# A change to a kernel

A Trainium2 kernel in raw Bass. Each change is traced through the code before it is run; then its result is given, and at the end why.

## The inputs

From the reference program:

~~~python
D_MODEL = 1024
BATCH = 1
SEQ = 512
DEPTH = 1
GRID_W = 64
CTX_LEN = 256
MLA_HEADS = 8
QK_NOPE = 64
QK_ROPE = 32
QK_DIM = QK_NOPE + QK_ROPE
V_DIM = 64
Q_LORA = 384
KV_LORA = 256
ROPE_THETA = 10000.0
Q_BLOCK = 128
F_GROUPS = 4
F_GROUP_DIM = 128
D_F = F_GROUPS * F_GROUP_DIM
OFF_Q = 0
OFF_KV = OFF_Q + Q_LORA
OFF_KPE = OFF_KV + KV_LORA
OFF_F = OFF_KPE + QK_ROPE
OFF_GA = OFF_F + D_F
OFF_GB = OFF_GA + D_MODEL
N_IN = OFF_GB + D_MODEL
N_EXPERTS = 16
D_EXPERT = 512
CAPACITY_FACTOR = 2
EPS = 1e-6
LRU_HEADS = 16
LRU_HEAD_DIM = 64
D_LRU = LRU_HEADS * LRU_HEAD_DIM
SC_GROUPS = 8
SC_GROUP_DIM = 64
D_SC = SC_GROUPS * SC_GROUP_DIM
D_MIX = D_LRU + D_SC
D_IN = 2 * D_LRU + 3 * D_SC
LRU_CONV_WIDTH = 4
SC_CONV_WIDTH = 3
RG_C = 8.0
D_FF = 3 * D_MODEL
FFN_CONV_WIDTH = 3
_drawn_inputs = setup_inputs
def setup_inputs(seed=0):
    out = dict(first_inputs(seed))
    for name, value in second_inputs(seed + 1).items():
        if name != "x":
            out[name + "_2"] = value
    return out
def setup_inputs(seed=0):
    import zlib
    import numpy as np
    out = dict(_drawn_inputs(seed))
    spreads = {}
    factors = {'ctx': 5.746,
     'c_ctx': 4.001,
     'b_mod': 3.425,
     'norm1_g': 8.0,
     'q_a_norm_g': 8.0,
     'kv_a_norm_g': 8.0,
     'w_q_up': 3.367,
     'q_norm_g': 8.0,
     'k_norm_g': 8.0,
     'norm2_g': 7.982,
     'norm1_g_2': 3.651,
     'lru_ba_2': 64.0,
     'lru_bx_2': 64.0,
     'norm2_g_2': 22.408,
     'final_g_2': 7.484,
     'lru_conv_b_2': 8.0}
    for name, (base, spread) in spreads.items():
        noise = np.random.default_rng([zlib.crc32(name.encode()), seed]).standard_normal(out[name].shape)
        drawn = base * np.exp(spread * noise) if base else spread * noise
        out[name] = __import__('jax').numpy.asarray(drawn.astype(out[name].dtype))
    for name, factor in factors.items():
        out[name] = (out[name] * factor).astype(out[name].dtype)
    return out
~~~

## The kernel

This version passes the check below. Parts that the changes do not touch are left out, as marked.

~~~python
import concourse.bass as bass
from concourse import mybir
from contextlib import ExitStack
F32 = mybir.dt.float32
F32R = mybir.dt.float32r
I32 = mybir.dt.int32
U32 = mybir.dt.uint32
ALU = mybir.AluOpType
ACT = mybir.ActivationFunctionType
AX = mybir.AxisListType
P = 128
T = 512
TC = 256
TK = T + TC
D = 1024
KD = D // P
EPS = 1e-6
H = 8
QK = 96
# ... lines 20 to 22 left out
QL = 384 // P
KL = 256 // P
NF = 512 // P
TT = T // P
# ... lines 27 to 37 left out
CH = 2048
NRAW = 4
NHL = 3
NEX = 17
EX_CHUNKS = 12
SECTIONS = [("s1", 19, True), ("mod_b", 16, False), ("wo", 2, True), ("w_out", 4, True),
# ... lines 44 to 51 stand in the diff
def cq_block(j, k):
    return S1_QKV + k // 4 * 32 * B + (j * 4 + k % 4) * B
# ... lines 54 to 71 left out
        self.at = {}
    def add(self, *name):
        assert name not in self.at, name
        self.at[name] = len(self.at)
# ... lines 76 to 79 left out
class Plan:
    def __init__(self):
        self.tiles = Order()
        self.bank, self.freed, self.prev = [], [], []
# ... lines 84 to 92 left out
    def add(self, *name, by="dve", raw=(), split=(), bank=None):
        t = len(self.tiles)
        self.tiles.add(*name)
        b = self.banks[(t - self.start) % self.nb] if bank is None else bank
        self.bank.append(b)
        if isinstance(by, str):
            self.counts[by] += 1
            by = (by, self.counts[by])
        self.freed.append(by)
        self.prev.append(self.owner.get(b))
        self.owner[b] = t
        for c in raw:
            self.last_user["raw", c] = t
        for c in split:
            self.last_user["split", c] = t
    def freed_count(self, t):
        return self.freed[t][1]
def section_start(name, split_only):
    n = 0
    for s, k, split in SECTIONS:
        if s == name:
# ... lines 114 to 120 stand in the diff
        nonlocal ns, nr
        out.append((split, ns if split else nr))
        ns, nr = ns + split, nr + (not split)
    for name, k, split in SECTIONS:
# ... lines 125 to 132 left out
CHUNKS = raw_chunks()
RAW_OF_RAW = [n for n, (s, _) in enumerate(CHUNKS) if not s]
RAW_OF_SPLIT = [n for n, (s, _) in enumerate(CHUNKS) if s]
# ... lines 136 to 141 stand in the diff
EX_SLOT = EX_W[2:] + [10, 11, 12, 13, 15, 16, 14] + EX_RAW + EX_W[:2]
EX_FIRST = [11, 12, 13, 14, 15, 16, 0, 1, 2, 3, 4, 5, 6, 7]
# ... lines 144 to 147 left out
def blocks(base, first, count, width=B):
    return range(base + first // CH, base + (first + count * width - 1) // CH + 1)
def split_steps():
# ... lines 151 to 159 left out
    for j in range(KL):
# ... lines 161 to 172 stand in the diff
        o.add("q", h)
# ... lines 174 to 192 left out
SPLITS = split_steps()
# ... lines 194 to 212 left out
def make_plan():
    p = Plan()
    s1 = SPLIT0["s1"]
# ... lines 216 to 233 left out
    for g in range(NF):
        p.add("f", g, by=("lo_done", SPLITS["f", g] + 1), split=blocks(s1, S1_F + g * 8 * B, 8 if g < NF - 1 else 12))
# ... lines 236 to 248 stand in the diff
                  split=[c for k in range(QL) for c in blocks(s1, q_block(half, k), 1, QW)])
    p.phase(6)
    for j in range(KD):
# ... lines 252 to 261 stand in the diff
        p.add("v", t, by="act", split=blocks(s1, S1_V, 8), bank=6 + t % 2)
# ... lines 263 to 265 left out
        p.add("qT", h, by=("lo_done", SPLITS["q", h] + 1), bank=5)
# ... lines 267 to 281 stand in the diff
            if k == SUMS_AFTER and h >= 2 and h % 2 == 0:
# ... lines 283 to 298 left out
    for t, half in X_TOK[:2]:
        p.add("x_tok", t, half, by="act")
    p.add("aff_t", bank=7)
    for t, half in X_TOK[2:]:
# ... lines 303 to 336 left out
        for half in range(2):
# ... lines 338 to 374 left out
PLAN = make_plan()
TILE = PLAN.tiles
LAST = PLAN.last_user
NSPLIT = len(RAW_OF_SPLIT)
def split_due(c):
    due = [LAST["split", c - NHL] + 1] if c >= NHL else [(TILE["rows", 0], TILE["rows", 1], TILE["rows", 1] + 1)[c]]
    if c >= SPLIT0["w_in_2"]:
        due.append(TILE["gate_e", PAIRS - 1] + 1)
    if c == LAST_SPLIT + 1:
        due.append(TILE["combine", PAIRS - 1, 0] + 1)
    if c == LAST_SPLIT + 2:
        due.append(TILE["combine", PAIRS - 1, KD - 1] + 1)
    if SPLIT0["wo"] <= c < SPLIT0["w_in_2"]:
        due.append(TILE["sT", min(1 + 2 * (c - SPLIT0["wo"]), H - 1), 5])
# ... lines 389 to 393 left out
def build(nc, stream, cols_d, x_d, ctx_d, router_d, wab_d, rope_t_d, dftc_d, ident_d, iota_d, c_rows_d, xt_d, out):
    with ExitStack() as ctx:
        base = 16512
        def at(name, kb, shape, dt=F32):
            return nc.alloc_sbuf_tensor_at(name, shape, dt, offset=base + int(kb * 1024))
        def sem(name):
            return ctx.enter_context(nc.semaphore(name))
        raw = at("raw", 0, [P, NRAW, CH])
# ... lines 402 to 404 left out
        R = 80
# ... lines 406 to 414 left out
        def part(off, n):
# ... lines 416 to 442 left out
        ckv_hi = at("ckv_hi", R + 92, [P, KL, TK], F32R)
# ... lines 444 to 451 stand in the diff
        w_kpe = at("w_kpe", R + 107, [P, KD, 2, ROPE], F32R)
        rope_t = at("rope_t", R + 111.75, [P, 2 * TT + 4, ROPE])
        rope_k = at("rope_k", R + 115, [P, 2 * TT, ROPE])
        k_raw = at("k_raw", R + 116, [P, KT, ROPE])
# ... lines 456 to 467 stand in the diff
        sqs_k = at("sqs_k", R + 108, [P, 2, T])
# ... lines 469 to 476 left out
        q_lo = [at("q_lo0", R + 20, [QK + 1, T], F32R), at("q_lo1", R + 102, [QK + 1, T], F32R)]
        k_hi = [at("k_hi0", R + 22, [QK + 1, TK], F32R), at("k_hi1", R + 86, [QK + 1, TK], F32R)]
        k_lo = [at("k_lo0", R + 25, [QK + 1, TK], F32R), at("k_lo1", R + 89, [QK + 1, TK], F32R)]
# ... lines 480 to 557 left out
        raw_full = [sem(f"raw_full{i}") for i in range(NRAW)]
# ... lines 559 to 564 left out
        w_lo_done = sem("w_lo_done")
# ... lines 566 to 568 left out
        tile_full = sem("tile_full")
        freed_act = sem("freed_act")
        freed_dve = sem("freed_dve")
        hi_done = sem("hi_done")
        lo_done = sem("lo_done")
# ... lines 574 to 591 left out
        rows_copied = sem("rows_copied")
        cols_done = sem("cols_done")
        pre_done = sem("pre_done")
        act_seq = sem("act_seq")
# ... lines 596 to 602 stand in the diff
        ksq_done = sem("ksq_done")
        ksum_done = sem("ksum_done")
        ktok_done = sem("ktok_done")
        mx_done = sem("mx_done")
        o_full = sem("o_full")
        v_done = sem("v_done")
        resid_done = sem("resid_done")
# ... lines 610 to 613 left out
        ids_done = sem("ids_done")
# ... lines 615 to 620 left out
        logit_max = sem("logit_max")
# ... lines 622 to 628 left out
        act_done = sem("act_done")
        act_t_done = sem("act_t_done")
        conv_done = sem("conv_done")
# ... lines 632 to 650 left out
        lru_i_done = sem("lru_i_done")
# ... lines 652 to 658 stand in the diff
        block = ctx.enter_context(nc.Block())
        def col(name, j=0, n=1):
            return cols[:, COLS[name] + j:COLS[name] + j + n]
        def bank(*name):
            return psum[:, PLAN.bank[TILE[name]], :]
        s1_kpe = SPLIT0["s1"] + S1_KPE // CH, S1_KPE % CH
        def full(eng, *name):
            eng.wait_ge(tile_full, TILE[name] + 1)
        @block.sync
        def _(sp):
            sp.dma_start(cols[:], cols_d).then_inc(cols_in, 16)
            def load(n, slot):
                sp.dma_start(raw[:, slot, :], stream[n, :, :]).then_inc(raw_full[slot], 16)
# ... lines 672 to 693 left out
            def refill(n):
                split, k = CHUNKS[n - NRAW]
# ... lines 696 to 708 left out
                    sp.wait_ge(tile_full, LAST["split", LAST_SPLIT - NHL + (i - NRAW) // 2] + 1)
# ... lines 710 to 739 left out
        def _(pool):
# ... lines 741 to 750 left out
            def lo(c, slot, raw_slot):
                pool.wait_ge(w_hi_done, c + 1)
                if LAST_SPLIT <= c < LAST_SPLIT + NHL:
                    pool.wait_ge(ex_used, last_in(4 + NHL + slot) + 1)
                if c == LAST_SPLIT + 1:
                    pool.wait_ge(lo_done, SPLITS["g", KD - 1] + 1)
                    w = slice(0, CH // 2)
                    nc.gpsimd.tensor_tensor(w_lo[:, slot, w], raw[:, raw_slot, w], w_hi[:, slot, w].bitcast(F32),
                                            ALU.subtract).then_inc(w_lo_half, 1)
                    w = slice(CH // 2, CH)
                    nc.gpsimd.tensor_tensor(w_lo[:, slot, w], raw[:, raw_slot, w], w_hi[:, slot, w].bitcast(F32),
                                            ALU.subtract).then_inc(w_lo_done, 1)
                    return
                w = slice(0, CH // 2)
                nc.gpsimd.tensor_tensor(w_lo[:, slot, w], raw[:, raw_slot, w], w_hi[:, slot, w].bitcast(F32), ALU.subtract)
                w = slice(CH // 2, CH)
                nc.gpsimd.tensor_tensor(w_lo[:, slot, w], raw[:, raw_slot, w], w_hi[:, slot, w].bitcast(F32),
                                        ALU.subtract).then_inc(w_lo_done, 1)
            def gather_tokens():
                pool.wait_ge(xt_in, 16 * len(X_TOK))
                for i in range(PAIRS):
# ... lines 772 to 774 left out
                    nc.gpsimd.indirect_dma_start(
                        out=xg[:, i % 2, :], out_offset=None, in_=xt_d,
                        in_offset=bass.IndirectOffsetOnAxis(ap=ids[:, i:i + 1], axis=0)).then_inc(gathered[i % 2], 16)
            def add_probs(h):
                if h >= 2:
                    pool.wait_ge(tile_full, TILE["sums", h // 2 - 1] + 1)
                acc = psums[h % 2]
                for k in range(1, KT if h < H - 1 else KT - 1):
                    pool.wait_ge(freed_act, PLAN.freed_count(TILE["sT", h, k]))
# ... lines 784 to 787 left out
            for c in range(1, NSPLIT):
                if SPLIT0["wo"] <= c <= SPLIT0["wo"] + NHL:
                    add_probs(2 * (c - SPLIT0["wo"]))
                    add_probs(2 * (c - SPLIT0["wo"]) + 1)
                    if c > SPLIT0["wo"]:
                        pool.wait_ge(att_done, c - SPLIT0["wo"])
# ... lines 794 to 799 stand in the diff
            seen = [0]
            def open_tile(*name):
                t = TILE[name]
                prev = PLAN.prev[t]
                if prev is not None:
                    pe.wait_ge(freeing[PLAN.freed[prev][0]], PLAN.freed_count(prev))
                return psum[:, PLAN.bank[t], :]
            def weights(base, off, width):
                c, o = base + off // CH, off % CH
                assert o + width <= CH
                if c == 0 and seen[0] == 0 and o + width <= CH // 2:
                    if o == 0:
                        pe.wait_ge(w_lo_first, 1)
                    return w_hi[:, 0, o:o + width], w_lo[:, 0, o:o + width]
                if c == LAST_SPLIT + 1 and o + width <= CH // 2:
                    if o == 0:
                        pe.wait_ge(w_lo_half, 1)
                elif c + 1 > seen[0]:
                    pe.wait_ge(w_lo_done, c + 1)
                    seen[0] = c + 1
                return w_hi[:, c % NHL, o:o + width], w_lo[:, c % NHL, o:o + width]
            def mm3(o, w, x, start, stop):
                mm(o, w[0], x[0], start=start, stop=False)
                mm(o, w[0], x[1], start=False, stop=False)
                return mm(o, w[1], x[0], start=False, stop=stop)
            def done(ins):
                ins.then_inc(tile_full, 1)
# ... lines 827 to 831 left out
                o = open_tile("rows", g)
# ... lines 833 to 955 left out
            def latent_columns(k):
# ... lines 957 to 959 left out
                for t in range(2 * k, min(2 * k + 2, TT + KT)):
                    src, at_ = (sq_q, t) if t < TT else (sq_kv, t - TT)
# ... lines 962 to 968 left out
            pe.wait_ge(freed_act, PLAN.freed_count(TILE["kpe", 1]))
# ... lines 970 to 973 left out
            open_tile("ssq_c")
# ... lines 975 to 1000 stand in the diff
                    tok = slice(t * P, t * P + P)
                    for k in range(QL):
                        last = mm3(o[:, 0:QW], (cq_hi[:, k, tok], cq_lo[:, k, tok]), weights(s1, q_block(half, k), QW),
                                   k == 0, k == QL - 1)
                    done(last)
            for j in range(KD):
# ... lines 1007 to 1023 stand in the diff
                    last = mm3(o, (ckv_hi[:, k, tok], ckv_lo[:, k, tok]), weights(s1, off + k * T, T),
# ... lines 1025 to 1027 left out
                token_rows(open_tile("uk", t), t, S1_K)
            for t in range(KT):
                token_rows(open_tile("v", t), t, S1_V)
            def head_t(h):
                for s in range(2):
                    o = open_tile("kT", h, s)
                    for i, t in enumerate(range(0, TT) if s == 0 else range(TT, KT)):
                        pe.wait_ge(ktok_done, t + 1)
# ... lines 1036 to 1038 left out
                pe.wait_ge(qtok_done, (h // HH + 1) * TT)
# ... lines 1040 to 1043 left out
            def max_tile(h, q, s):
                b = h % 2
                o = open_tile("mx", h, q, s)
                pe.wait_ge(hi_done, SPLITS["q", h] + 1)
                done(mm(o[:, 0:KH], q_hi[b][0:QK, q * P:(q + 1) * P], k_hi[b][0:QK, s * KH:(s + 1) * KH],
                        start=True, stop=True))
            def max_pair(h, q):
                for s in range(2):
                    max_tile(h, q, s)
            def max_row(h):
                o = open_tile("mx_row", h)
                pe.wait_ge(mx_done, h + 1)
# ... lines 1056 to 1069 stand in the diff
                for s in range(2):
                    last = mm(psum[s * VD:s * VD + VD, 6 + h % 2, :], v[:, k + s, h * VD:h * VD + VD], probs[k + s][:],
# ... lines 1072 to 1074 left out
            def prob_sums(j):
# ... lines 1076 to 1078 left out
                if tail:
# ... lines 1080 to 1082 left out
                    done(mm(o[VD:P, :], ones[:, 0:VD], psums[1][:], start=False, stop=True))
                    return
# ... lines 1085 to 1091 stand in the diff
                    o = open_tile("sT", h, k)
                    if k == 0:
                        pe.wait_ge(lo_done, SPLITS["q", h] + 1)
                        pe.wait_ge(freed_act, PLAN.freed_count(TILE["mx_row", h]))
                    tok = slice(k * P, k * P + P)
# ... lines 1097 to 1451 left out
            def token_tile(n):
# ... lines 1453 to 1463 left out
                for k in range(4):
                    w, tok, j = slice(k * P, (k + 1) * P), slice(t * P, (t + 1) * P), half * 4 + k
# ... lines 1466 to 1470 left out
            def half_columns(s):
                tok = slice(s * FH, s * FH + FH)
# ... lines 1473 to 1492 left out
        def _(act):
            A = nc.scalar.activation
            nsplit = [0]
            def split_weights(t):
                while 0 < nsplit[0] < NSPLIT and SPLIT_DUE[nsplit[0]] <= t:
                    c = nsplit[0]
                    n = RAW_OF_SPLIT[c]
# ... lines 1500 to 1505 stand in the diff
                    nsplit[0] += 1
            def take(*name):
                split_weights(TILE[name])
                full(act, *name)
                return bank(*name)
            def hi(dst, src, **kw):
                A(dst, src, ACT.Identity if "bias" in kw else ACT.Copy, **kw).then_inc(hi_done, 1)
# ... lines 1513 to 1557 left out
            def square(dst, src):
                A(dst, src, ACT.Square).then_inc(sq_done, 1)
# ... lines 1560 to 1569 left out
            A(k_rows[:, 0:T], take("kpe", 0)[0:2 * ROPE, :], ACT.Copy).then_inc(freed_act, 1)
# ... lines 1571 to 1574 left out
            A(k_rows[:, T:TK], take("kpe", 1)[0:2 * ROPE, 0:TC], ACT.Copy).then_inc(freed_act, 1)
            for g in range(NF):
                hi(f_hi[:, g, :], take("f", g))
# ... lines 1578 to 1598 stand in the diff
                for t in range(TT):
# ... lines 1600 to 1604 left out
            for j in range(KD):
                A(ga[:, j, :], take("ga", j), ACT.Sigmoid).then_inc(freed_act, 1)
# ... lines 1607 to 1614 stand in the diff
                    act.wait_ge(ksum_done, t - 1)
                A(sqs_k[:, t % 2, :], o, ACT.Square).then_inc(ksq_done, 1)
            for t in range(KT):
                A(v[:, t, :], take("v", t), ACT.Copy, scale=rcol[:, TT + t:TT + t + 1]).then_inc(freed_act, 1)
# ... lines 1619 to 1627 left out
            def max_row(h):
                A(q_hi[h % 2][QK:QK + 1, :], take("mx_row", h)[0:1, :], ACT.Copy, scale=-1.0).then_inc(freed_act, 1)
            def output(h):
                act.wait_ge(o_full, h + 1)
                r0 = (h % 2) * VD
                A(att[r0:r0 + VD, h // 2, :], psum[VD - r0:2 * VD - r0, 6 + h % 2, :], ACT.Copy).then_inc(o_raw, 1)
            def output_sums(j):
# ... lines 1635 to 1637 left out
                A(rs_first[:], o[:, 0:FH], ACT.Copy)
# ... lines 1639 to 1646 stand in the diff
                if h + 1 < H:
                    for part in range(3):
                        head_hi(h + 1, part)
                for k in range(KT):
# ... lines 1651 to 1653 left out
                    A(probs[k][:], o, ACT.Exp, scale=QK ** -0.5).then_inc(freed_act, 1)
# ... lines 1655 to 1674 left out
            def residual_squares(names, buf, base, slots=2, part=None, acc=None):
                for j in range(KD):
# ... lines 1677 to 1681 left out
                    if acc is None:
                        dst = buf[:, j, :]
# ... lines 1684 to 1861 left out
        def _(dve):
            V = nc.vector
            n = [0]
            def link(ins):
                n[0] += 1
                ins.then_inc(dve_seq, 1)
                dve.wait_ge(dve_seq, n[0])
            def pre_(ins):
                ins.then_inc(pre_done, 1)
            def lo(dst, src, hi_part, *name):
                dve.wait_ge(hi_done, SPLITS[name] + 1)
                return V.tensor_tensor(dst, src, hi_part.bitcast(F32), ALU.subtract)
            def take(*name):
                full(dve, *name)
                return bank(*name)
# ... lines 1877 to 1909 left out
            def norm(count, mk_pre, mk_lo, first=0):
# ... lines 1911 to 1915 left out
            def mk0(src, a, r, w):
                def f(j):
# ... lines 1918 to 1921 left out
                    dst = first_pre if w == "h" and j == 0 else pre[:, j % 2, 0:src.shape[2]]
# ... lines 1923 to 1925 left out
            def lo0(dst, hi_t, i, w, width):
                def f(j):
                    dve.wait_ge(hi_done, SPLITS[w, j] + 1)
                    src = first_pre if w == "h" and j == 0 else pre[:, j % 2, 0:width]
# ... lines 1930 to 1942 left out
            inverse_norms(take("ssq_cc"), 2, [(0, 2, 1.0 / D)])
# ... lines 1944 to 1949 stand in the diff
                                       op1=ALU.subtract).then_inc(lo_done, 1)
            sums = [0]
            def latent_sum(dst, src, squares):
                dve.wait_ge(sq_done, 5 + squares)
                V.tensor_tensor(dst, dst, src, ALU.add).then_inc(latent_sums, 1)
# ... lines 1955 to 1963 left out
            dve.wait_ge(hi_done, SPLITS["ckv_c", KL - 1] + 1)
# ... lines 1965 to 1976 left out
            def rotary_keys():
# ... lines 1978 to 1980 left out
                dve.wait_ge(kr_done, 1)
# ... lines 1982 to 1987 left out
                src, sin = view(k_raw[:, 0:TT, :]), view(rope_k[:, TT:2 * TT, :])
# ... lines 1989 to 1997 left out
            evac_lo(f_lo[:, 2, :], f_hi[:, 2, :], "f", 2)
            inverse_norms(take("ssq_c"), 10, [(0, 4, 1.0 / (QL * P)), (4, 6, 1.0 / (KL * P))])
# ... lines 2000 to 2020 stand in the diff
                for t in range(TT):
# ... lines 2022 to 2036 left out
            def q_rows(half):
                if half == 1:
                    full(dve, "uq", 1, TT - 1)
                for t in range(TT):
# ... lines 2041 to 2043 left out
                    dst = q_tok[half][:, t, :, :]
                    sin = rope_t[:, TT + t, :].rearrange("p (a f c) -> p a f c", a=2, f=2)
# ... lines 2046 to 2054 left out
                    V.tensor_tensor(dst[:, :, NOPE:QK], dst[:, :, NOPE:QK], r.to_broadcast([P, HH, ROPE]), ALU.mult)\
                        .then_inc(qtok_done, 1)
            for half in range(2):
# ... lines 2058 to 2076 stand in the diff
                    .then_inc(ksum_done, 1)
            dve.wait_ge(ksum_done, KT)
            link(V.tensor_tensor(ks_v[:], ks_v[:], r2[:, TT:TT + KT].unsqueeze(2).to_broadcast([P, KT, H]), ALU.mult))
            link(V.tensor_tensor(ks_v[:], ks_v[:], kpe_s.unsqueeze(2).to_broadcast([P, KT, H]), ALU.add))
            link(V.tensor_scalar(ks_v[:], ks_v[:], 1.0 / QK, EPS, ALU.mult, ALU.add))
# ... lines 2082 to 2085 left out
            for t in range(KT):
                r = r_k[:, t, :].unsqueeze(2)
                V.tensor_tensor(k_tok[t][:, :, 0:NOPE], bank("uk", t).rearrange("p (h d) -> p h d", h=H),
                                r_nope[:, t, :].unsqueeze(2).to_broadcast([P, H, NOPE]), ALU.mult)
                V.tensor_tensor(k_tok[t][:, :, NOPE:QK], kr_tok[:, t, :].unsqueeze(1).to_broadcast([P, H, ROPE]),
                                r.to_broadcast([P, H, ROPE]), ALU.mult).then_inc(ktok_done, 1)
            full(dve, "v", KT - 1)
            V.memset(q_lo[1][QK:QK + 1, :].bitcast(F32), 0.0).then_inc(v_done, 1)
            def head_part(name, dst, hi_, tile, w, g):
                dve.wait_ge(hi_done, SPLITS[name] + 1)
                V.scalar_tensor_tensor(out=dst[0:QK, w], in0=bank(*tile)[0:QK, 0:w.stop - w.start],
                                       scalar=cols[0:QK, COLS[g]:COLS[g] + 1], in1=hi_[0:QK, w].bitcast(F32),
                                       op0=ALU.mult, op1=ALU.subtract).then_inc(lo_done, 1)
# ... lines 2099 to 2221 left out
            V.tensor_copy(tok_affs[:, :, :, 0:2], col("tok", 0, 2 * TT).rearrange("p (t c) -> p t c", c=2).unsqueeze(2)
                          .to_broadcast([P, TT, PAIRS, 2]))
# ... lines 2224 to 2486 left out
def kernel(**inputs):
# ... lines 2488 to 2492 left out
    def tiles(w, m=B):
        k, n = w.shape
        return w.reshape(k // P, P, n // m, m).transpose(1, 2, 0, 3).reshape(P, -1)
    def rows(w):
# ... lines 2497 to 2503 left out
    ang = 2 * np.pi * ((tt[:, None] * tt[None, :]) % T) / T
    norm = 1.0 / np.sqrt(T * P)
# ... lines 2506 to 2512 stand in the diff
    for axis, pos in enumerate((tt // 64, tt % 64)):
        an = (pos.astype(f)[:, None] * inv[None, :]).astype(f)
# ... lines 2515 to 2529 left out
    mod = w_mod[:, 2 * D:].T.reshape(-1, P, D).transpose(1, 0, 2).reshape(P, -1)
    w_in = a["w_in"][0]
# ... lines 2532 to 2543 stand in the diff
        parts += [(ckv_first_block(j, k), wkv[k * P:(k + 1) * P, j * P:(j + 1) * P]) for j in range(KL) if k < 2]
    for half in range(2):
        for k in range(QL):
            parts.append((q_block(half, k), wqu[k * P:(k + 1) * P, half * QW:(half + 1) * QW]))
    s1 = pad(parts, 19 * CH)
# ... lines 2549 to 2613 left out
~~~

## The check

Each version is built for the chip and then run in the instruction-level simulator with its race detector on. The run must end, and the outputs must be finite and agree with the reference within bounds. A version can fail by a data race, a semaphore race, a deadlock, NaN or inf, wrong values, a read of memory that it has not written, or a refusal by the build. The simulator fills memory that was never written with NaN and refuses most reads of bytes that still belong to an earlier tile. The race detector takes semaphore waits and drains, with what follows from them, as order. Queue order serves between TensorE's matmuls and transposes, except in the row-tile case below; on another engine it does not order a compute instruction's write after an earlier compute instruction's read, whatever the distance. It also counts as data races, when nothing orders them, two engines on one PSUM bank and 32-partition quadrant, reads included; two matmuls from different row tiles of one tiling mode into one bank and quadrant; and two Pool instructions in which different Q7 cores both read or both write the same 16 partitions, the cores being counted from each operand's start partition. A wait on an engine's compute instruction covers its earlier compute instructions. Most reads of SBUF or PSUM bytes last written under another tensor's name are refused, padding included.

## Change 1, to the kernel above

~~~diff
--- before.py
+++ after.py
@@ -44,8 +44,11 @@
             ("w_in_2", 14, True), ("w_out_2", 6, True), ("ffn", 36, True)]
 B = 128
 S1_QKV, S1_KPE, S1_F, S1_DFT = 0, 44 * B, 46 * B, 80 * B
-S1_Q, S1_GA, S1_GB, S1_K, S1_V = 96 * B, 115 * B, 179 * B, 260 * B, 268 * B
-S1_FO = [(243 + j * NF) * B if j < KD // 2 else (276 + (j - KD // 2) * NF) * B for j in range(KD)]
+S1_Q, S1_GA, S1_GB, S1_K, S1_V = 96 * B, 115 * B, 179 * B, 272 * B, 280 * B
+FO_PARTS = [(15, 243 * B, (0, 1)), (16, 256 * B, (2, 3, 7)), (18, 288 * B, (4, 5, 6))]
+S1_FO = {j: first + i * 5 * B for _, first, js in FO_PARTS for i, j in enumerate(js)}
+CF = 64
+EW = T // 2 + 2
 FH = T // 2
 HH = H // 2
 QW = HH * QK
@@ -114,7 +117,7 @@
             return n
         if split or not split_only:
             n += k
-MOD_BEHIND = {8: 1, 9: 1, 10: 2, 11: 2, 12: 2, 13: 2, 14: 2, 15: 2, 16: 2}
+MOD_BEHIND = {8: 1, 9: 1, 10: 2, 11: 2, 12: 2, 13: 2, 14: 2, 15: 2, 16: 1, 17: 1}
 def raw_chunks():
     out, ns, nr = [], 0, 0
     def add(split):
@@ -136,6 +139,7 @@
 SPLIT0 = {s: section_start(s, True) for s, _, sp in SECTIONS if sp}
 RAW_N = {s: sum(k for _, k, _ in SECTIONS[:i]) for i, (s, _, _) in enumerate(SECTIONS)}
 LAST_SPLIT = SPLIT0["w_in_2"]
+FO_CHUNKS = [SPLIT0["s1"] + c for c, _, _ in FO_PARTS]
 RING_EX = RAW_N["w_in_2"]
 EX_RAW = [(RING_EX + i) % NRAW for i in range(NRAW)]
 EX_W = [s for c in range(LAST_SPLIT, LAST_SPLIT + NHL) for s in (4 + c % NHL, 4 + NHL + c % NHL)]
@@ -161,12 +165,12 @@
         o.add("ckv_c", j)
     for g in range(NF):
         o.add("f", g)
-    for g in range(NF + 1):
-        if g < NF:
-            o.add("f_ch", g, 0)
-            o.add("f_ch", g, 1)
-        if g >= 1:
-            o.add("four", g - 1)
+    for g in range(NF):
+        o.add("f_ch", g)
+    for gp in range(2):
+        o.add("four_e", gp)
+        o.add("four_s", gp)
+    o.add("four_x")
     for h in range(H):
         o.add("k", h, 0)
         o.add("k", h, 1)
@@ -236,13 +240,12 @@
         if g == 1:
             p.add("kr", by=("kr_done", 1), bank=6)
             p.add("ssq_c", by=("rcol_done", 3), bank=7)
-    for g in range(NF + 1):
-        if g < NF:
-            p.add("f_ch", g, 0, by=("lo_done", SPLITS["f_ch", g, 0] + 1))
-            p.add("f_ch", g, 1, by=("lo_done", SPLITS["f_ch", g, 1] + 1))
-        if g >= 1:
-            p.add("four_s", g - 1, by="act", split=blocks(s1, S1_DFT, 16))
-            p.add("four", g - 1, by=("four_done", g), split=blocks(s1, S1_DFT, 16))
+    for g in range(NF):
+        p.add("f_ch", g, by=("lo_done", SPLITS["f_ch", g] + 1))
+    for gp in range(2):
+        p.add("four_e", gp, by=("lo_done", SPLITS["four_e", gp] + 1), split=blocks(s1, S1_DFT, 16))
+        p.add("four_s", gp, by=("lo_done", SPLITS["four_s", gp] + 1), split=blocks(s1, S1_DFT, 16))
+    p.add("four_x", by=("lo_done", SPLITS["four_x"] + 1), split=blocks(s1, S1_DFT, 16))
     for half in range(2):
         for t in range(TT):
             p.add("uq", half, t, by=("qtok_done", half * TT + t + 1), bank=half * TT + t,
@@ -252,10 +255,11 @@
         p.add("ga", j, by="act", split=blocks(s1, S1_GA + j * 8 * B, 8))
     for j in range(KD):
         p.add("gb", j, by="act", split=blocks(s1, S1_GB + j * 8 * B, 8))
-    def four_o(j, bank=None):
-        p.add("four_o", j, by=("resid_done", j + 1), split=blocks(s1, S1_FO[j], NF), bank=bank)
+    def four_o(j, name, bank=None):
+        p.add(name, j, by=("resid_done", j + 1) if name == "four_o" else "act", split=blocks(s1, S1_FO[j], 5), bank=bank)
     for j in range(KD // 2):
-        four_o(j)
+        four_o(j, "four_o")
+        four_o(j, "four_d")
     for t in range(KT):
         p.add("uk", t, by=("ktok_done", t + 1), split=blocks(s1, S1_K, 8), bank=t)
     for t in range(KT):
@@ -267,15 +271,17 @@
     def max_pair(h, q):
         for s in range(2):
             p.add("mx", h, q, s, bank=3 + s)
-    four_o(4, 0)
+    for j, b in ((4, (6, 7)), (5, (0, 1))):
+        four_o(j, "four_o", b[0])
+        four_o(j, "four_d", b[1])
     head_t(0)
-    four_o(5, 1)
-    for j in (6, 7):
-        four_o(j, (2, 0)[j - 6])
-        for i in range(4 * (j - 6), 4 * (j - 5)):
-            p.add("mx", 0, i // 2, i % 2, bank=6 + i % 2)
+    for j, b in ((6, (2, 1)), (7, (7, 6))):
+        four_o(j, "four_o", b[0])
+        max_pair(0, 2 * (j - 6))
+        four_o(j, "four_d", b[1])
+        max_pair(0, 2 * (j - 6) + 1)
     head_t(1)
-    p.add("mx_row", 0, by="act", bank=2)
+    p.add("mx_row", 0, by="act", bank=0)
     for h in range(H):
         for k in range(KT):
             p.add("sT", h, k, by="act", bank=k % 3)
@@ -444,8 +450,14 @@
         ckv_lo = at("ckv_lo", R + 98, [P, KL, TK], F32R)
         f_hi = at("f_hi", R + 32, [P, NF, T], F32R)
         f_lo = at("f_lo", R + 40, [P, NF, T], F32R)
-        fc_hi = at("fc_hi", R + 48, [P, 2, 2, 2, 256], F32R)
-        fc_lo = at("fc_lo", R + 56, [P, 2, 2, 2, 256], F32R)
+        fc_hi = at("fc_hi", R + 48, [P, TT, 2, NF, CF], F32R)
+        fc_lo = at("fc_lo", R + 56, [P, TT, 2, NF, CF], F32R)
+        e_hi = at("e_hi", R + 32, [P, 2, EW], F32R)
+        e_lo = at("e_lo", R + 34.03125, [P, 2, EW], F32R)
+        o_hi = at("o_hi", R + 36.0625, [P, 2, FH], F32R)
+        o_lo = at("o_lo", R + 38.0625, [P, 2, FH], F32R)
+        four_d = [at("four_d0", R + 31, [P, FH]), at("four_d1", R + 40.0625, [P, FH])]
+        xs = at("xs", R + 120.75, [32 + NF, EW], F32R)
         ga = at("ga", R + 48, [P, KD, T])
         gbf = at("gbf", R + 64, [P, KD, T])
         k_rows = at("k_rows", R + 104, [2 * ROPE, TK])
@@ -456,12 +468,10 @@
         k_sq = at("k_sq", R + 116.75, [P, KT, ROPE])
         k_sw = at("k_sw", R + 117.5, [P, TT, 2, 2, 8])
         kr_tok = at("kr_tok", R + 113.25, [P, KT, ROPE])
-        dftc = at("dftc", R + 119, [P, 256])
-        dftc_hi = at("dftc_hi", R + 120, [P, 256], F32R)
-        dftc_lo = at("dftc_lo", R + 121, [P, 256], F32R)
+        dftc = at("dftc", R + 119, [P, 2 * CF])
+        dftc_hi = at("dftc_hi", R + 119.5, [P, 2 * CF], F32R)
+        dftc_lo = at("dftc_lo", R + 120, [P, 2 * CF], F32R)
         c_rows = at("c_rows", R + 104, [P, D])
-        four_f = at("four_f", R + 72, [P, 2, T])
-        four_sin = at("four_sin", R + 76, [P, 2, FH])
         sqs_q = at("sqs_q", R + 64, [P, 2, QW])
         q_sw = at("q_sw", R + 67, [P, HH, 2, 2, 8])
         q_tok = [at("q_tok0", R + 114, [P, TT, HH, QK]), at("q_tok1", R + 80, [P, TT, HH, QK])]
@@ -596,7 +606,8 @@
         dve_seq = sem("dve_seq")
         ones_done = sem("ones_done")
         kr_done = sem("kr_done")
-        four_done = sem("four_done")
+        fo_folded = sem("fo_folded")
+        rows_set = sem("rows_set")
         qsq_done = sem("qsq_done")
         qsum_done = sem("qsum_done")
         qtok_done = sem("qtok_done")
@@ -652,7 +663,7 @@
         gl_done = sem("gl_done")
         ffz_done = sem("ffz_done")
         freeing = {"act": freed_act, "dve": freed_dve, "lo_done": lo_done, "resid_done": resid_done,
-                   "four_done": four_done, "ids_done": ids_done, "kr_done": kr_done, "qtok_done": qtok_done, "ktok_done": ktok_done, "logit_max": logit_max, "rows_copied": rows_copied, "act_done": act_done, "conv_done": conv_done,
+                   "ids_done": ids_done, "kr_done": kr_done, "qtok_done": qtok_done, "ktok_done": ktok_done, "logit_max": logit_max, "rows_copied": rows_copied, "act_done": act_done, "conv_done": conv_done,
                    "pre_done": pre_done, "accg_done": accg_done, "accu_done": accu_done,
                    "silu_e": silu_e, "act_t_done": act_t_done,
                    "rcol_done": rcol_done, "lru_b_done": lru_b_done, "gcol_done": gcol_done}
@@ -794,6 +805,15 @@
                 if c == LAST_SPLIT:
                     gather_tokens()
                 lo(c, c % NHL, RAW_OF_SPLIT[c] % NRAW)
+                if c == FO_CHUNKS[2] - 1:
+                    pool.wait_ge(tile_full, TILE["gb", KD - 1] + 1)
+                    pool.wait_ge(w_lo_done, c + 1)
+                    nc.gpsimd.memset(k_hi[0][QK:QK + 1, :].bitcast(F32), 1.0).then_inc(rows_set, 1)
+                    pool.wait_ge(rows_set, 1)
+                    nc.gpsimd.memset(k_lo[0][QK:QK + 1, :].bitcast(F32), 0.0).then_inc(rows_set, 1)
+                    pool.wait_ge(rows_set, 2)
+                    nc.gpsimd.memset(q_lo[0][QK:QK + 1, :].bitcast(F32), 0.0).then_inc(rows_set, 1)
+                    pool.wait_ge(rows_set, 3)
         @block.tensor
         def _(pe):
             mm = nc.tensor.matmul
@@ -975,26 +995,27 @@
             fourier_in(2, latent_columns)
             rcols[0] += 1
             fourier_in(3)
-            for g in range(NF + 1):
-                if g < NF:
-                    pe.wait_ge(lo_done, SPLITS["f", g] + 1)
-                    for half in range(2):
-                        o = open_tile("f_ch", g, half)
-                        for t in range(2):
-                            tok = slice((2 * half + t) * P, (2 * half + t + 1) * P)
-                            last = mm3(o[:, t * 256:(t + 1) * 256], (f_hi[:, g, tok], f_lo[:, g, tok]),
-                                       (dftc_hi[:], dftc_lo[:]), True, True)
-                        done(last)
-                if g >= 1:
-                    pe.wait_ge(lo_done, SPLITS["f_ch", g - 1, 1] + 1)
-                    for name, part, first, n in (("four_s", 1, FH, FH), ("four", 0, 0, FH + 2)):
-                        o = open_tile(name, g - 1)
-                        a = slice(part * P, part * P + P)
-                        for t in range(TT):
-                            x_hi, x_lo = weights(s1, S1_DFT + t * T, T)
-                            last = mm3(o[:, 0:n], (fc_hi[:, (g - 1) % 2, t // 2, t % 2, a], fc_lo[:, (g - 1) % 2, t // 2, t % 2, a]),
-                                       (x_hi[:, first:first + n], x_lo[:, first:first + n]), t == 0, t == TT - 1)
-                        done(last)
+            for g in range(NF):
+                pe.wait_ge(lo_done, SPLITS["f", g] + 1)
+                o = open_tile("f_ch", g)
+                for t in range(TT):
+                    tok = slice(t * P, (t + 1) * P)
+                    last = mm3(o[:, t * 2 * CF:(t + 1) * 2 * CF], (f_hi[:, g, tok], f_lo[:, g, tok]),
+                               (dftc_hi[:], dftc_lo[:]), True, True)
+                done(last)
+            def positions(name, part, first, n, channels, rows=P):
+                o = open_tile(*name)[0:rows, 0:n]
+                for t in range(TT):
+                    x_hi, x_lo = weights(s1, S1_DFT + t * T, T)
+                    last = mm3(o, (channels(fc_hi[:, t, part, :, :]), channels(fc_lo[:, t, part, :, :])),
+                               (x_hi[:, first:first + n], x_lo[:, first:first + n]), t == 0, t == TT - 1)
+                done(last)
+            for gp in range(2):
+                pe.wait_ge(lo_done, SPLITS["f_ch", 2 * gp + 1] + 1)
+                pair = lambda x: x[:, 2 * gp:2 * gp + 2, :].rearrange("p g c -> p (g c)")
+                positions(("four_e", gp), 0, 0, EW, pair)
+                positions(("four_s", gp), 1, FH, FH, pair)
+            positions(("four_x",), 1, 0, EW, lambda x: x[:, :, 0], NF)
             for half in range(2):
                 for t in range(TT):
                     o = open_tile("uq", half, t)
@@ -1007,17 +1028,22 @@
                 done(project(open_tile("ga", j), s1, S1_GA + j * 8 * B, B, ks, hx))
             for j in range(KD):
                 done(project(open_tile("gb", j), s1, S1_GB + j * 8 * B, B, ks, hx))
-            pe.wait_ge(lo_done, SPLITS["four", NF - 1] + 1)
-            def four_out(j, behind=None):
-                o = open_tile("four_o", j)
-                for k in range(NF):
-                    last = mm3(o, weights(s1, S1_FO[j] + k * B, B), (f_hi[:, k, :], f_lo[:, k, :]), k == 0, k == NF - 1)
-                    if k == NF - 1:
-                        done(last)
-                    if behind is not None:
-                        behind(k)
+            pe.wait_ge(lo_done, SPLITS["four_x"] + 1)
+            def four_even(j):
+                o = open_tile("four_o", j)[:, 0:EW]
+                for gp in range(2):
+                    mm3(o, weights(s1, S1_FO[j] + gp * B, B), (e_hi[:, gp, :], e_lo[:, gp, :]), gp == 0, False)
+                x_hi, x_lo = weights(s1, S1_FO[j] + 4 * B, B)
+                mm(o, x_hi[0:32 + NF, :], xs[:], start=False, stop=False)
+                done(mm(o, x_lo[0:NF, :], xs[0:NF, :], start=False, stop=True))
+            def four_odd(j):
+                o = open_tile("four_d", j)[:, 0:FH]
+                for gp in range(2):
+                    last = mm3(o, weights(s1, S1_FO[j] + (2 + gp) * B, B), (o_hi[:, gp, :], o_lo[:, gp, :]), gp == 0, gp == 1)
+                done(last)
             for j in range(KD // 2):
-                four_out(j)
+                four_even(j)
+                four_odd(j)
             def token_rows(o, t, off):
                 tok = slice(t * P, t * P + P)
                 for k in range(KL):
@@ -1056,14 +1082,20 @@
                 for q in range(TT):
                     last = nc.tensor.transpose(o[0:1, q * P:(q + 1) * P], mxq[:, q:q + 1], ident[:])
                 done(last)
-            four_out(4)
+            for j in (4, 5):
+                four_even(j)
+                four_odd(j)
             head_t(0)
-            four_out(5)
-            four_out(6, lambda k: max_tile(0, k // 2, k % 2))
-            four_out(7, lambda k: max_tile(0, 2 + k // 2, k % 2))
+            for j in (6, 7):
+                four_even(j)
+                max_pair(0, 2 * (j - 6))
+                four_odd(j)
+                max_pair(0, 2 * (j - 6) + 1)
             head_t(1)
             max_row(0)
             def pv_pair(h, k):
+                if k == 0 and h == 0:
+                    pe.wait_ge(resid_done, KD)
                 if k == 0 and h >= 2:
                     pe.wait_ge(o_sum, h - 1)
                 pe.wait_ge(freed_act, PLAN.freed_count(TILE["sT", h, k + 1]))
@@ -1085,7 +1117,8 @@
                 for s in range(2):
                     last = mm(o[s * VD:s * VD + VD, :], ones[:, 0:VD], psums[s][:], start=True, stop=True)
                 done(last)
-            pe.wait_ge(v_done, 2)
+            pe.wait_ge(v_done, 1)
+            pe.wait_ge(rows_set, 3)
             for h in range(H):
                 b = h % 2
                 for k in range(KT):
@@ -1500,6 +1533,8 @@
                     if SPLIT_DUE[c]:
                         act.wait_ge(tile_full, SPLIT_DUE[c])
                     act.wait_ge(raw_full[n % NRAW], 16 * (n // NRAW + 1))
+                    if c in FO_CHUNKS:
+                        act.wait_ge(fo_folded, FO_CHUNKS.index(c) + 1)
                     if LAST_SPLIT <= c < LAST_SPLIT + NHL:
                         act.wait_ge(ex_used, last_in(4 + c % NHL) + 1)
                     A(w_hi[:, c % NHL, :], raw[:, n % NRAW, :], ACT.Copy).then_inc(w_hi_done, 1)
@@ -1578,21 +1613,12 @@
                 if g == 2:
                     full(act, "kr")
                     act.dma_start(c_rows[:], c_rows_d).then_inc(c_rows_in, 16)
-            for g in range(NF + 1):
-                if g < NF:
-                    for half in range(2):
-                        full(act, "f_ch", g, half)
-                        o = bank("f_ch", g, half)
-                        if g >= 2:
-                            full(act, "four", g - 2)
-                        hi(fc_hi[:, g % 2, half, :, :], o.rearrange("p (t c) -> p t c", t=2))
-                if g >= 1:
-                    full(act, "four_s", g - 1)
-                    A(four_sin[:, g % 2, :], bank("four_s", g - 1)[:, 0:FH], ACT.Copy).then_inc(freed_act, 1)
-                    if g == NF - 1:
-                        split_weights(TILE["four", g - 1])
-                    act.wait_ge(four_done, g)
-                    hi(f_hi[:, g - 1, :], four_f[:, g % 2, :])
+            for g in range(NF):
+                hi(fc_hi[:, :, :, g, :], take("f_ch", g).rearrange("p (t s c) -> p t s c", t=TT, s=2))
+            for gp in range(2):
+                hi(e_hi[:, gp, :], take("four_e", gp)[:, 0:EW])
+                hi(o_hi[:, gp, :], take("four_s", gp)[:, 0:FH])
+            hi(xs[0:NF, :], take("four_x")[0:NF, 0:EW])
             act.wait_ge(c_rows_in, 16)
             A(c_rows[:], c_rows[:], ACT.Silu).then_inc(c_rows_done, 1)
             for half in range(2):
@@ -1607,8 +1633,13 @@
             act.wait_ge(qtok_done, 2 * TT)
             for j in range(KD):
                 A(gbf[:, j, :], take("gb", j), ACT.Sigmoid).then_inc(freed_act, 1)
+            def four_copy(j):
+                o = take("four_d", j)
+                if j >= 2:
+                    act.wait_ge(resid_done, j - 1)
+                A(four_d[j % 2][:], o[:, 0:FH], ACT.Copy).then_inc(freed_act, 1)
             for j in range(KD // 2):
-                split_weights(TILE["four_o", j])
+                four_copy(j)
             for t in range(KT):
                 o = take("uk", t)
                 if t >= 2:
@@ -1639,8 +1670,12 @@
                 if j >= 2:
                     act.wait_ge(att_done, j - 1)
                 A(rs_second[j % 2][:], o[:, FH:T], ACT.Copy).then_inc(freed_act, 1)
+            for j in (4, 5):
+                four_copy(j)
             for part in range(3):
                 head_hi(0, part)
+            for j in (6, 7):
+                four_copy(j)
             nc.scalar.preload_act_table(ACT.Exp)
             max_row(0)
             for h in range(H):
@@ -1944,6 +1979,7 @@
             norm(KD, mk0(c0, a1c, take("bc_c")[:, 0:TC], "hc"), lo0(hc_lo, hc_hi, 1, "hc", TC))
             dve.wait_ge(act_seq, 1)
             link(V.tensor_tensor(dftc_lo[:], dftc[:], dftc_hi[:].bitcast(F32), ALU.subtract))
+            link(V.memset(xs[:].bitcast(F32), 0.0))
             def latent_lo(dst, src, hi_part, gain, *name):
                 dve.wait_ge(hi_done, SPLITS[name] + 1)
                 V.scalar_tensor_tensor(out=dst, in0=src, scalar=gain, in1=hi_part.bitcast(F32), op0=ALU.mult,
@@ -2000,21 +2036,16 @@
             dve.wait_ge(rcol_done, 3)
             V.tensor_tensor(r2, rcol, rcol, ALU.mult)
             evac_lo(f_lo[:, 3, :], f_hi[:, 3, :], "f", 3)
-            for g in range(NF + 1):
-                if g < NF:
-                    for half in range(2):
-                        o = take("f_ch", g, half)
-                        dve.wait_ge(hi_done, SPLITS["f_ch", g, half] + 1)
-                        V.tensor_tensor(fc_lo[:, g % 2, half, :, :], o.rearrange("p (t c) -> p t c", t=2),
-                                        fc_hi[:, g % 2, half, :, :].bitcast(F32), ALU.subtract).then_inc(lo_done, 1)
-                if g >= 1:
-                    dve.wait_ge(freed_act, PLAN.freed_count(TILE["four_s", g - 1]))
-                    o, s, y = take("four", g - 1), four_sin[:, g % 2, :], four_f[:, g % 2, :]
-                    V.tensor_copy(y[:, 0:FH + 1:FH], o[:, 0:FH + 1:FH])
-                    V.tensor_tensor(y[:, 1:FH], o[:, 1:FH], s[:, 1:FH], ALU.add)
-                    V.tensor_tensor(y[:, T - 1:FH:-1], o[:, 1:FH], s[:, 1:FH], ALU.subtract).then_inc(four_done, 1)
-                    dve.wait_ge(four_done, g)
-                    lo(f_lo[:, g - 1, :], y, f_hi[:, g - 1, :], "four", g - 1).then_inc(lo_done, 1)
+            def four_lo(dst, hi_part, src, *name):
+                dve.wait_ge(hi_done, SPLITS[name] + 1)
+                V.tensor_tensor(dst, src, hi_part.bitcast(F32), ALU.subtract).then_inc(lo_done, 1)
+            for g in range(NF):
+                four_lo(fc_lo[:, :, :, g, :], fc_hi[:, :, :, g, :],
+                        take("f_ch", g).rearrange("p (t s c) -> p t s c", t=TT, s=2), "f_ch", g)
+            for gp in range(2):
+                four_lo(e_lo[:, gp, :], e_hi[:, gp, :], take("four_e", gp)[:, 0:EW], "four_e", gp)
+                four_lo(o_lo[:, gp, :], o_hi[:, gp, :], take("four_s", gp)[:, 0:FH], "four_s", gp)
+            four_lo(xs[32:32 + NF, :], xs[0:NF, :], take("four_x")[0:NF, 0:EW], "four_x")
             rope_tables(0, rope_t)
             def q_sums(half):
                 v_ = bank("uq", half, 0)[:, QW:QW + TT * HH]
@@ -2058,19 +2089,35 @@
                 q_sums(half)
                 q_rows(half)
             dve.wait_ge(c_rows_done, 1)
+            def fold_four(i):
+                c, first, js = FO_PARTS[i]
+                n = RAW_OF_SPLIT[FO_CHUNKS[i]]
+                dve.wait_ge(raw_full[n % NRAW], 16 * (n // NRAW + 1))
+                w = raw[:, n % NRAW, first - c * CH:first - c * CH + len(js) * 5 * B].rearrange("p (j b) -> p j b", b=5 * B)
+                a, b = w[:, :, 0:2 * B], w[:, :, 2 * B:4 * B]
+                link(V.tensor_tensor(a, a, b, ALU.add))
+                V.scalar_tensor_tensor(out=b, in0=b, scalar=-2.0, in1=a, op0=ALU.mult, op1=ALU.add).then_inc(fo_folded, 1)
+            def four_gate(j):
+                o, d = take("four_o", j), four_d[j % 2]
+                dve.wait_ge(freed_act, PLAN.freed_count(TILE["four_d", j]))
+                V.tensor_tensor(o[:, T - 1:FH:-1], o[:, 1:FH], d[:, 1:FH], ALU.subtract)
+                link(V.tensor_tensor(o[:, 1:FH], o[:, 1:FH], d[:, 1:FH], ALU.add))
+                V.tensor_tensor(gbf[:, j, :], o, gbf[:, j, :], ALU.mult).then_inc(resid_done, 1)
             for c in range(16):
                 modulation_b(c)
-            def four_gate(j):
-                o = take("four_o", j)
-                dve.wait_ge(freed_act, PLAN.freed_count(TILE["gb", j]))
-                V.tensor_tensor(gbf[:, j, :], o, gbf[:, j, :], ALU.mult).then_inc(resid_done, 1)
-            for j in range(KD // 2):
-                four_gate(j)
-            V.memset(k_hi[0][QK:QK + 1, :].bitcast(F32), 1.0)
-            V.memset(k_lo[0][QK:QK + 1, :].bitcast(F32), 0.0)
-            V.memset(q_lo[0][QK:QK + 1, :].bitcast(F32), 0.0)
-            V.memset(k_hi[1][QK:QK + 1, :].bitcast(F32), 1.0)
-            V.memset(k_lo[1][QK:QK + 1, :].bitcast(F32), 0.0).then_inc(v_done, 1)
+                if c == 4:
+                    V.memset(k_hi[1][QK:QK + 1, :].bitcast(F32), 1.0)
+                    V.memset(k_lo[1][QK:QK + 1, :].bitcast(F32), 0.0)
+                if c == 11:
+                    fold_four(0)
+                if c == 13:
+                    fold_four(1)
+                if c == 14:
+                    four_gate(0)
+                    four_gate(1)
+            four_gate(2)
+            four_gate(3)
+            fold_four(2)
             for t in range(KT):
                 dve.wait_ge(ksq_done, t + 1)
                 V.tensor_reduce(ks_v[:, t, :], sqs_k[:, t % 2, :].rearrange("p (h d) -> p h d", h=H), AX.X, ALU.add)\
@@ -2506,7 +2553,8 @@
     dft = rows(np.concatenate([np.cos(ang[:, :FH + 1]), -np.sin(ang[:, 1:FH])], axis=1).astype(f))
     cc = np.arange(P)
     angc = 2 * np.pi * ((cc[:, None] * cc[None, :]) % P) / P
-    dftc = np.concatenate([np.cos(angc) * norm, np.sin(angc) * norm], axis=1).astype(f)
+    dftc = np.concatenate([np.cos(angc[:, :1]) * (norm / 2), np.cos(angc[:, 1:CF]) * norm, np.cos(angc[:, CF:CF + 1]) * norm,
+                           np.sin(angc[:, 1:CF]) * norm], axis=1).astype(f)
     nfreq = ROPE // 4
     inv = (1.0 / (f(10000.0) ** (np.arange(nfreq, dtype=f) / f(nfreq)))).astype(f)
     rope = np.zeros((ROPE, 2, T), f)
@@ -2532,12 +2580,17 @@
     offs = np.cumsum([0, 384, 256, 32, 512, 1024, 1024])
     wq, wkv, wkpe, wf, wga, wgb = (w_in[:, offs[i]:offs[i + 1]] for i in range(6))
     wqu, wkvu = a["w_q_up"][0], a["w_kv_up"][0].reshape(256, H, NOPE + VD)
-    wfo = tiles(a["w_fourier"][0])
+    wfo = a["w_fourier"][0].reshape(NF, P, KD, B)
+    mirror = (P - np.arange(CF)) % P
     parts = [(S1_KPE, rows(wkpe)), (S1_F, tiles(wf)),
              (S1_DFT, dft), (S1_GA, tiles(wga)), (S1_GB, tiles(wgb)),
              (S1_V, rows(wkvu[:, :, NOPE:].reshape(256, H * VD))), (S1_K, rows(wkvu[:, :, :NOPE].reshape(256, H * NOPE)))]
     for j in range(KD):
-        parts.append((S1_FO[j], wfo[:, j * NF * B:(j + 1) * NF * B]))
+        parts += [(S1_FO[j] + gp * B, wfo[2 * gp:2 * gp + 2, :CF, j].reshape(P, B)) for gp in range(2)]
+        parts += [(S1_FO[j] + (2 + gp) * B, wfo[2 * gp:2 * gp + 2, mirror, j].reshape(P, B)) for gp in range(2)]
+        middle = np.zeros((P, B), f)
+        middle[0:NF] = middle[32:32 + NF] = wfo[:, CF, j]
+        parts.append((S1_FO[j] + 4 * B, middle))
     for k in range(KD):
         parts += [(cq_block(j, k), wq[k * P:(k + 1) * P, j * P:(j + 1) * P]) for j in range(QL)]
         parts += [(ckv_block(j, k), wkv[k * P:(k + 1) * P, j * P:(j + 1) * P]) for j in range(KL)]
~~~

### Trace

1. The diff, hunk by hunk.
 - Constants: S1_K and S1_V move to 272B and 280B and S1_FO changes; FO_PARTS, CF=64 and EW=258 are new. MOD_BEHIND changes its last entries.
 - FO_CHUNKS is new. In SPLITS and the plan, f_ch becomes one tile per group, with four_e, four_s, four_x and a new four_d; the banks for j=4..7 and mx_row change.
 - SBUF: fc_*, e_*, o_*, four_d, xs and dftc* change places or shapes. Semaphores: fo_folded and rows_set are new, four_done goes.
 - Pool: three row memsets after chunk FO_CHUNKS[2]-1.
 - PE: new Fourier loops, four_even and four_odd, max_pair placement, and waits on resid_done, v_done 1 and rows_set 3.
 - ACT: a fo_folded wait, new hi copies, four_copy.
 - DVE: xs memset, four_lo, fold_four, a new four_gate, k_hi[1]/k_lo[1] memsets moved.
 - Host: dftc and the Fourier weights are re-laid.

2. Chunk arithmetic. gb ends at 179+64=243B. Chunk 15 starts at 240B; j=0,1 take 243..253B. Chunk 16 holds 256..271B, chunk 17 K and V at 272..288B, chunk 18 takes 288..303B of 304B. No five-block group crosses a chunk, so `assert o + width <= CH` holds.

3. Is the algebra right? dftc is cos 0..63 with column 0 halved, then cos 64 and sin 1..63. The fold gives a+b, then -2b+(a+b)=a-b. At c=0, mirror is 0, so a+b=2w meets the halved cosine, and a-b=0 kills the cos-64 column in the odd part. Channel 64 comes through four_x (part 1, channel 0, position cosines). The middle block holds its weights on rows 0..3 and 32..35, matching xs rows 0..3 (hi) and 32..35 (lo); x_lo[0:4] supplies the third product. Position 257 of the even tile is a stray sine column, but the reversed write covers 511..257. The values hold.

4. SBUF in bytes. fc_hi is 4·2·4·64·4=8192 at R+48, and fc_lo the same at R+56. e_hi takes 2064 bytes from R+32 and ends before R+34.03125. e_lo ends before R+36.0625; o_hi and o_lo end at R+40.0625, where four_d1 starts. xs takes 1032 bytes from R+120.75, above dftc_lo, which ends at R+120.5. Later owners of the xs bytes and of R+31 are in left-out lines and are not guessed.

5. Do e_hi writes race with readers of f_hi? ACT writes after take("four_e",0). PE issued that after all f_ch tiles, each behind the DVE count for f_lo. PE reads and DVE reads are both covered.

6. xs: DVE memsets all 36 rows under that name, linked. ACT writes rows 0..3 after four_x is full, a tile behind DVE lo_done counts later than the memset. DVE writes rows 32..35 after hi_done. PE waits `SPLITS["four_x"] + 1`. Closed.

7. Fold against the split. DVE waits raw_full of the chunk, folds, and increments fo_folded; ACT waits 1, 2, 3 before copying that chunk. In fold_four the first operation is linked, so the second may overwrite b, which the first read. Pool's lo reads raw after w_hi_done. Closed.

8. Deadlock? Modulation chunks behind split chunks 8..14 number 12, so fold_four(0) after c=11 meets chunk 15 next in the ring. Two more follow chunk 15, so fold_four(1) follows c=13 and meets chunk 16. Index 14 follows 16 and index 15 follows 17; then comes chunk 18. Gates 0 and 1 after c=14 need only chunk 15. four_copy(2) waits resid_done 1, already given by gate 0. No cycle shows in printed lines.

9. Row memsets. Pool waits for gb's last tile and its own subtract, and the three writes chain on rows_set 1, 2, 3; PE waits rows_set 3 before the scores. The DVE memsets of k_hi[1] and k_lo[1] precede the v_done increment. Earlier owners of those rows are not printed.

10. four_d buffers. ACT waits `resid_done, j - 1` before writing buffer j%2 again: at j=2 this is 1, so gate 0 is complete. DVE waits freed_act for four_d j before reading it. Closed.

11. four_gate inside itself. Take j=0, o being its whole 512-column bank. The lines are
 `V.tensor_tensor(o[:, T - 1:FH:-1], o[:, 1:FH], d[:, 1:FH], ALU.subtract)`
 `link(V.tensor_tensor(o[:, 1:FH], o[:, 1:FH], d[:, 1:FH], ALU.add))`.
 The first reads PSUM columns 1..255 and writes 511..257. It increments nothing, and no wait stands behind it. The second writes columns 1..255 of the same bank. Is the second's write ordered after the first's read? The link's increment and wait come after the second instruction, so they order only the third. Both are VectorE, and the check does not take queue order there for a write after an earlier read. The Trainium skill describes a pipe flush between DVE operations but warns that it is no data fence; the detector accepts only waits and explicit drains. No semaphore stands between the two, unlike in fold_four. The pair is unordered for every j from 0 to 7.

12. Compare the removed form: it read o in both subtract and add but wrote into four_f, so no read column was overwritten. Working in place in PSUM creates the new hazard.

13. Remaining PE places. four_even's matmuls have K=128, 36 and 4, all starting at row 0, so they are not different row tiles of one mode. four_x has M=4, N=258 (1032 bytes, inside a bank). In the late part, max_pair(0,1) needs mx(0,0) freed, while four_d(6) is issued before it, so a DVE gate for 6 can proceed. The DVE order there is left out.

14. Weighing. Values, chunk order, folding and buffer handoffs close. The in-place pair in four_gate does not: a write over columns read by the instruction before it, with no wait between, on every schedule and first at j=0. The forecast is a data race reported there; the remaining doubt is whether the detector really flags adjacent VectorE instructions.

Verdict before the run: it fails with a data race (chance of passing: 22 in 100).

### Result

The version deadlocked.

~~~text
DeadlockException: Deadlock detected!
simulate(): machine quiescent with 47 timeline(s) still parked — deadlock:
  core 0 I-2317: parked on SemWait { wait: SyncWait { sync_type: semaphore, id: 181, ant_name: Some("resid_done"), wait_mode: sem_ge_imm, wait_value: Some(3), wait_reg: None }, receive_overhead_ns: 29 }
  core 0 I-2336: parked on Devic
~~~

## Trying a fix

The cut message shows one wait, `resid_done` 3, which `four_gate(2)` must give. Chunk 18 has `SPLIT_DUE` from the last user of chunk 15, `four_d` 1, plus one, which is `four_o` 2 (likely no later due moves it). ACT's `take("four_d", 2)` therefore first splits chunk 18 and waits `fo_folded` 3. The diff puts `fold_four(2)` after `four_gate(2)`, and that gate waits `freed_act` from the copy behind the same take. ACT and DVE wait on each other; step 8 missed this. The third fold must precede gate 2. Its load needs only chunk 16 split, so moving it suffices. Step 11's unordered in-place pair in `four_gate` is a separate matter: the subtract that reads columns 1..255 gets a link too.

~~~diff
--- before.py
+++ after.py
@@ -2101,5 +2101,5 @@
                 o, d = take("four_o", j), four_d[j % 2]
                 dve.wait_ge(freed_act, PLAN.freed_count(TILE["four_d", j]))
-                V.tensor_tensor(o[:, T - 1:FH:-1], o[:, 1:FH], d[:, 1:FH], ALU.subtract)
+                link(V.tensor_tensor(o[:, T - 1:FH:-1], o[:, 1:FH], d[:, 1:FH], ALU.subtract))
                 link(V.tensor_tensor(o[:, 1:FH], o[:, 1:FH], d[:, 1:FH], ALU.add))
                 V.tensor_tensor(gbf[:, j, :], o, gbf[:, j, :], ALU.mult).then_inc(resid_done, 1)
@@ -2116,7 +2116,7 @@
                     four_gate(0)
                     four_gate(1)
+            fold_four(2)
             four_gate(2)
             four_gate(3)
-            fold_four(2)
             for t in range(KT):
                 dve.wait_ge(ksq_done, t + 1)
~~~

With the fold first, DVE needs only chunk 18 in the ring. That follows the split of chunk 16, whose own fold comes after modulation 13, so ACT can split 18 and copy `four_d` 2. The added link orders the gate's write after the read, and `link` counts itself. The risk lies in left-out lines: the late DVE order of gates and maxima, and earlier owners of moved buffers. Both repairs are firm, so passing is likelier than not. Chance of passing: 77 in 100.

The patched version passed the check.

The run confirms that folding chunk 18 before gate 2 removes the cycle; it was not made on a chip. Moving the fold cures the fault and keeps the change. Gates 2 and 3 lose nothing by it: the copy that gate 2 waits for stands behind the split of chunk 18, which needs that chunk loaded and folded. The exact due tile of chunk 18 rests on left-out lines that finish `SPLIT_DUE`; the passing run fits it. No run tested the added link alone, so no run shows its need. "Its load needs only chunk 16 split" is too narrow: Pool's `lo` reads that slot too.

## Why change 1 failed

The deciding rule comes from the code: each engine's waits run in program order, so whatever gives an increment must not stand behind work that needs a step which the waiting engine takes only after that wait. Before the change, a split waited for tiles, its load and slot use, and for no fold on VectorE. A chip would hang too: the Trainium skill's page on debugging hangs lists unsatisfiable semaphore waits as a cause.

The trace in hindsight. Step 8 went wrong: "four_copy(2) waits resid_done 1, already given by gate 0. No cycle shows in printed lines." It looked only at the explicit wait in `four_copy` and took `take` as a plain tile wait, although the printed `take` begins with `split_weights(TILE[name])`. Computing the due tile of chunk 18 and comparing it with `four_d` 2 would have shown the cycle. Its "Gates 0 and 1 after c=14 need only chunk 15" has the same fault: the last user of chunk 14 is `gb` 7, so by the printed due rule `take("four_d", 0)` first splits chunk 17, though that closes no cycle. Step 7 closed the fold against the split for bytes, not for when the split falls due. Step 14 repeated the error in saying that "folding and buffer handoffs close".

Steps 11, 12 and 14 forecast a data race in `four_gate`. The failing run reported a deadlock, not that race, and the patched version has a link there. Under the check's stated rule it has no order. The Trainium skill describes VectorE as strict FIFO with a pipe flush between operations, and the hazard it measured there is a read after a write.

To carry over. When a new wait is put inside a helper that other calls trigger by a due tile, compute which call first reaches it, and check that the engine giving the increment does not first need something from that same call.
